# A change to a kernel

A Trainium2 kernel in raw Bass. Each change is traced through the code before it is run; then its result is given, and at the end why.

## The inputs

From the reference program:

~~~python
D_MODEL = 1024
BATCH = 1
SEQ = 256
DEPTH = 2
DEC_BATCH = 8
DEC_SEQ = 8
PAST_LEN = 1024
PAGE_SIZE = 128
D_MIX = D_MODEL
D_A = D_MIX // 2
H_A = 4
DV_A = D_A // H_A
DQK_A = DV_A // 2
D_B = D_MIX - D_A
H_B = 4
DK_B = D_B // H_B
DV_B = D_B // H_B
CONV_W = 4
CHUNK = 64
Q_BLOCK = 128
D_FF = 2816
N_EXPERTS = 8
TOP_K = 2
D_FF_E = 2816
ALPHA = (2 * DEPTH) ** 0.25
BETA_INIT = (8 * DEPTH) ** -0.25
LN_EPS = 1e-5
N_DENSE = (DEPTH + 1) // 2
N_MOE = DEPTH // 2
A_Q = 2 * H_A * DQK_A
A_K = 2 * H_A * DQK_A
A_V = H_A * DV_A
B_QKV = 3 * D_B
B_BETA = H_B
B_DECAY = H_B
B_GATE = D_B
D_IN = A_Q + A_K + A_V + B_QKV + B_BETA + B_DECAY + B_GATE
SPLIT_IDX = (A_Q, A_Q + A_K, A_Q + A_K + A_V, A_Q + A_K + A_V + B_QKV,
             A_Q + A_K + A_V + B_QKV + B_BETA, A_Q + A_K + A_V + B_QKV + B_BETA + B_DECAY)
kernel_name = 'hymba_diffattn_gdn_deepnorm_adaln_step'
~~~

The reference program's inputs, by name, type and shape:

~~~text
x_prompt: float32 [1, 256, 1024]
x_sample: float32 [8, 8, 1024]
cache_k: float32 [2, 80, 128, 4, 128]
cache_v: float32 [2, 80, 128, 4, 128]
state_conv: float32 [2, 8, 3, 1536]
state_delta: float32 [2, 8, 4, 128, 128]
page_table: int32 [8, 8]
c_prompt: float32 [1, 1024]
c_sample: float32 [8, 1024]
w_in: float32 [2, 1024, 3592]
w_out: float32 [2, 1024, 1024]
lam_params: float32 [2, 4, 64]
subln_a: float32 [2, 128]
conv_w: float32 [2, 4, 1536]
a_log: float32 [2, 4]
dt_bias: float32 [2, 4]
norm_b: float32 [2, 128]
ada_w: float32 [2, 1024, 6144]
ada_b: float32 [2, 6144]
ln1_g: float32 [2, 1024]
ln1_b: float32 [2, 1024]
ln2_g: float32 [2, 1024]
ln2_b: float32 [2, 1024]
dense_w_up: float32 [1, 1024, 5632]
dense_w_down: float32 [1, 2816, 1024]
moe_router: float32 [1, 1024, 8]
moe_router_b: float32 [1, 8]
moe_w_up: float32 [1, 8, 1024, 5632]
moe_w_down: float32 [1, 8, 2816, 1024]
~~~

## The kernel

This version passes the check below. Parts that the changes do not touch are left out, as marked.

~~~python
from contextlib import ExitStack
import math
import numpy as np
import concourse.bass as bass
from concourse import mybir
ALU = mybir.AluOpType
ACT = mybir.ActivationFunctionType
AX = mybir.AxisListType
F32 = mybir.dt.float32
I32 = mybir.dt.int32
P = 128
D = 1024
KT = D // P
# ... lines 14 to 16 left out
NS = NSEQ * DSEQ
NTOK = SEQ + NS
DEPTH = 2
# ... lines 20 to 27 left out
NE = 8
# ... lines 29 to 31 left out
ALPHA = (2 * DEPTH) ** 0.25
LN_EPS = 1e-5
NEG = -1e30
LAM_INIT = [0.8 - 0.6 * math.exp(-0.3 * l) for l in range(DEPTH)]
SLOPE = [2.0 ** (-8.0 * (h + 1) / H) for h in range(H)]
LEVELS = [1, 2, 4, 8, 16, 32, 64]
TILES = [(0, 128), (128, 128), (256, 64)]
RING = 6
CH = 256
ADA_W = 2 * D
ADA_LATE = 2 * KT
WIN_COLS = [0, 256, 512, 768] + [1536 + 256 * j for j in range(6)] + [3080, 3336]
N_WIN = len(WIN_COLS)
N_VO = [6 + ADA_LATE + KT, 6 + ADA_LATE]
UP = FF // CH
DN_ROWS = [(0, 8), (8, 8), (16, 6)]
MLP_CH = 2 * UP + 4 * len(DN_ROWS)
MLP_POS = 36
POS_WIN = [KT, KT + N_WIN + N_VO[0] + MLP_POS]
POS_VO = [p + N_WIN for p in POS_WIN]
POS_MLP = [p + n for p, n in zip(POS_VO, N_VO)]
POS_ADA = [p + 2 for p in POS_VO]
POS_NEXT = POS_ADA[0] + ADA_LATE
POS_WO = [p - 4 for p in POS_MLP]
C_ID, C_TRI, C_TRIS, C_SAME, C_LEV = 0, 128, 256, 320, 384
C_SEQM = C_LEV + 7 * 128
C_LOW = C_SEQM + 8
C_ROW = C_LOW + 64
C_IOTA = C_ROW + 3
C_GRP = C_IOTA + NTOK
# ... lines 62 to 68 stand in the diff
BGROUPS = [(512 * c, 512) for c in range(5)] + [(2560, 256)]
STAGES = [(0, 5, 6), (1, 4, 7), (2, 3)]
N_ST = len(STAGES)
ST_POS = [0, 108, 216]
XN = 512
BLOCKS = XN // P
LAYOUTS = [[((0, 224), (224, 32), (256, 32)), ((0, 320), (320, 32), (352, 32)),
            ((0, 224), (320, 128), (224, 96)), ((0, 320), (320, 96), (416, 96))],
           [((0, 224), (256, 64), (224, 32)), ((0, 320), (320, 64), (384, 32)), ((0, 224), (320, 128), (224, 96))],
           [((0, 96), (96, 96)), ((0, 128), (128, 128)), ((0, 224), (224, 160))]]
PARTS = [[(64, 2, 0, 0), (32, 4, 64, 64)], [(64, 2, 128, 0), (32, 4, 96, 64)]]
TALL = [[(0, 128, 0), (128, 96, 2)], [(0, 32, 0), (32, 128, 2)]]
SIDE = 36
def up_turn(x, j):
    return 6 * (j // 2) + j % 2 if x == 0 else 6 * (j // 4) + 2 + j % 4
def down_turn(x, d):
    return 72 + up_turn(x, d)
def columns(segments):
    return max(c0 + n for c0, n in segments)
def blocks_of(segments):
    n = columns(segments)
    return [min(P, n - b) for b in range(0, n, P)]
def groups_of(n):
    return P // n if n in (32, 64) else 1
def row_pieces(c0, n):
    reach = {0: 128, 32: 32, 64: 64, 96: 32}
    out, at = [], 0
    while at < n:
        d = (c0 + at) % P
        m = min(reach[d], reach[at % P], n - at)
        out.append(((c0 + at) // P, d, at, m))
        at += m
    return out
def constant_tables():
    c = np.zeros((P, NC), np.float32)
    j, i = np.arange(P)[:, None], np.arange(P)[None, :]
    c[:, C_ID:C_ID + P] = j == i
    c[:, C_TRI:C_TRI + P] = j <= i
    js, is_ = j[:NS], i[:, :NS]
    c[:NS, C_TRIS:C_TRIS + NS] = (js <= is_) & (js // DSEQ == is_ // DSEQ)
    c[:NS, C_SAME:C_SAME + NS] = js // DSEQ == is_ // DSEQ
    for n, s in enumerate(LEVELS):
        c[:, C_LEV + n * P:C_LEV + (n + 1) * P] = (i // (2 * s) == j // (2 * s)) & (i % (2 * s) >= s) & (j % (2 * s) < s)
    c[:NS, C_SEQM:C_SEQM + 8] = np.arange(NS)[:, None] // DSEQ == np.arange(8)[None, :]
    e, f = np.arange(8)[:, None], np.arange(8)[None, :]
    c[:, C_LOW:C_LOW + 64] = (f < e).astype(np.float32).reshape(1, 64)
    row = np.arange(P)
    rh, ra, rm, rt = row // 32, (row // 16) % 2, (row // 8) % 2, row % 8
    c[:, C_ROW] = [SLOPE[h] for h in rh]
    c[:, C_ROW + 1] = rm == 0
    c[:, C_ROW + 2] = rm == 1
    c[:, C_GRP:C_GRP + 9] = (row % 32)[:, None] == np.arange(9)[None, :]
    for a in range(2):
# ... lines 122 to 128 stand in the diff
        dp[:, qt] = np.where(q >= k, k - q, NEG)
    ds = (np.arange(PAST)[None, :] - (PAST + rt[:, None])).astype(np.float32)
    dn = np.full((P, NPAIR, NS), NEG, np.float32)
    for i in range(NPAIR):
        for u in range(NS):
            seen = (2 * i + ra == u // DSEQ) & (u % DSEQ <= rt)
            dn[:, i, u] = np.where(seen, u % DSEQ - rt, NEG)
    return c, dp.reshape(P, 2 * SEQ), ds, dn.reshape(P, NPAIR * NS)
REGION = 12544
ARENA = 3 * 512 + 4 * P + 2 * SEQ + PAST + NPAIR * NS + DEPTH * 256 + 12 * 27 + 3 * 512
class Chain:
    def __init__(self, eng, sem):
        self.eng, self.sem, self.n, self.extra, self.start = eng, sem, 0, 0, 0
    def __call__(self, ins):
        self.n += 1
        ins.then_inc(self.sem, 1)
        self.eng.wait_ge(self.sem, self.extra + self.n)
    def loop(self, reg, per):
        self.extra, self.start = reg * per, self.n
    def done(self, per, times):
        assert self.n - self.start == per, (self.n - self.start, per)
        self.extra, self.n = 0, self.start + per * times
def trunk_kernel(nc, x_p, x_s, cache_k, cache_v, st_conv, st_delta, ptab, c_p, c_s, w_in, w_out, lam_p,
                 subln, conv_w, a_log, dt_bias, norm_b, ada_w, ada_b, ln1_g, ln1_b, ln2_g, ln2_b,
                 dw_up, dw_dn, m_r, m_rb, mw_up, mw_dn, t_c, t_dp, t_ds, t_dn,
                 y_p, y_s, k_p, v_p, cv_p, dl_p, k_s, v_s, cv_s, dl_s):
    with ExitStack() as ctx:
# ... lines 156 to 159 left out
        ps = ctx.enter_context(nc.psum_tensor("ps", [P, 8, 512], F32))
# ... lines 161 to 173 left out
        mod = sb("mod", [P, DEPTH, 48, 9])
# ... lines 175 to 185 left out
        lamb = piece(DEPTH * 256).rearrange("p (l n) -> p l n", l=DEPTH)
# ... lines 187 to 190 left out
        C = sb("C", [P, NC])
# ... lines 192 to 196 left out
        wba = sb("wba", [P, DEPTH * KT + 3, 8])
        wr = sb("wr", [P, KT + 3, NE])
        small = sb("small", [P, 128])
        route = sb("route", [P, 3, 3, NE + 1])
        cls = sb("cls", [P, NE], I32)
        order = sb("order", [P, NE], I32)
        lamw = sb("lamw", [P, 8])
        lamc = sb("lamc", [P, DEPTH, 2])
        adt = sb("adt", [P, 2, DEPTH, H])
        brb = sb("brb", [P, NE])
        pt_sb = sb("pt_sb", [1, NSEQ * NPG], I32)
        rowb = mixT[:, :, :].rearrange("p k t -> p (k t)")[0:27, 0:3 * 512]
        ctmp = sb("ctmp", [P, 2, NTOK])
# ... lines 210 to 231 left out
        Gb1, bbs1, DT, LT, QK1, X1, PP1, XT1, qd1, rT, rr, vn, kd1, s2, oG, sG = [g4() for _ in range(16)]
# ... lines 233 to 239 left out
        Gb0, bbs0, QK0, XT0, kd0, LM0, X0, PP0 = [g4() for _ in range(8)]
# ... lines 241 to 248 left out
        hrow = cut(3 * D).rearrange("p (a n) -> p a n", a=3)
# ... lines 250 to 252 left out
        Sel, SelG = [cut(3 * XN).rearrange("p (a t) -> p a t", a=3) for _ in range(2)]
# ... lines 254 to 258 left out
        silS, ffr = [piece(512) for _ in range(2)]
# ... lines 260 to 265 left out
        ident = C[:, C_ID:C_ID + P]
        tri = C[:, C_TRI:C_TRI + P]
# ... lines 268 to 293 left out
        s_narc = sem("narrow_products")
# ... lines 295 to 333 left out
        s_sO = sem("s_out")
# ... lines 335 to 374 left out
        s_hr = sem("h_rows")
        s_sel = sem("experts_chosen")
        s_pos = sem("slots_counted")
        s_route = sem("routing_ready")
# ... lines 379 to 395 left out
        s_fa = sem("expert_summed")
# ... lines 397 to 400 left out
        s_out = sem("outputs_stored")
# ... lines 402 to 422 left out
        def by_code(eng, i, code):
            c = eng.value_load(cls[0:1, i:i + 1], min_val=0, max_val=8)
# ... lines 425 to 437 left out
        def tables(sp):
# ... lines 439 to 441 left out
            ld(C[:], t_c)
            ld(xrow[:, 0:2, :], x_p[0].rearrange("(a p) n -> p a n", p=P))
            ld(xrow[0:NS, 2, :], x_s.rearrange("s t n -> (s t) n"))
            for l in range(DEPTH):
                ld(lamb[:, l, :], lam_p[l:l + 1].rearrange("o a b -> o (a b)").to_broadcast([P, 256]))
# ... lines 447 to 454 left out
        def late_tables(sp):
# ... lines 456 to 461 left out
            for l in range(DEPTH):
                ld_late(wba[:, l * KT:(l + 1) * KT, :], w_in[l][:, 3072:3080].rearrange("(k p) n -> p k n", p=P))
                ld_late(adt[:, 0, l, :], a_log[l:l + 1, :].to_broadcast([P, H]))
                ld_late(adt[:, 1, l, :], dt_bias[l:l + 1, :].to_broadcast([P, H]))
            ld_late(wr[:, 0:KT, :], m_r[0].rearrange("(k p) n -> p k n", p=P))
            ld_late(brb[:], m_rb[0:1, :].to_broadcast([P, NE]))
        N_TABLES, N_LATE = 16 * 15, 16 * 11
        @block.sync
        def _(sp):
# ... lines 471 to 497 left out
            for l in range(DEPTH):
# ... lines 499 to 516 left out
                else:
                    sp.wait_ge(s_mB, 3 * l)
                    sp.wait_ge(s_out, 16 * 8 * l)
# ... lines 520 to 535 left out
                else:
                    sp.wait_ge(s_route, 1)
                    for i, ranks in enumerate(STAGES):
                        ids = [sp.value_load(order[0:1, r:r + 1], min_val=0, max_val=NE - 1) for r in ranks]
# ... lines 540 to 573 left out
        def _(pool):
# ... lines 575 to 582 left out
            nc.gpsimd.memset(wba[:, DEPTH * KT:, :], 0.0).then_inc(s_ones, 1)
            nc.gpsimd.memset(wr[:, KT:, :], 0.0).then_inc(s_ones, 1)
            pool.wait_ge(s_pt, 16)
            def store(dst, src):
                pool.dma_start(dst, src).then_inc(s_out, 16)
            for l in range(DEPTH):
                if l > 0:
                    pool.wait_ge(s_mB, 3 * l)
                    pool.wait_ge(s_out, 16 * 8 * l)
# ... lines 592 to 595 left out
                        if not isinstance(s, int) or s > 0 or l > 0:
                            pool.wait_ge(s_kt, 64 * l + s * NPG + p - 7)
                        if isinstance(s, int) and s == 0 and p == 4:
                            pool.wait_ge(s_va, 2 * (l + 1))
                        pool.dma_start(key_slot(p), cache_k[l, bass.ds(pg, 1)].rearrange("o k h d -> (o k) (h d)")
                                       ).then_inc(s_kf[p], 16)
                pages(0)
                with pool.Fori(1, NSEQ) as s:
                    pages(s)
                numbers = [pool.value_load(pt_sb[0:1, bass.ds((NSEQ - 1) * NPG + p, 1)], min_val=0, max_val=NPOOL - 1) for p in range(NPG)]
                for p, pg in enumerate(numbers):
                    pool.wait_ge(s_kt, 64 * l + 57 + p)
                    pool.dma_start(key_slot(p), cache_v[l, bass.ds(pg, 1)].rearrange("o k h d -> (o k) (h d)")).then_inc(s_kf[p], 16)
                pool.wait_ge(s_va, 2 * (l + 1))
                store(v_p[l, 0].rearrange("(a p) h d -> p a (h d)", p=P), va[:, 0:2, :])
                store(v_s[l].rearrange("s t h d -> (s t) (h d)"), va[0:NS, 2, :])
                pool.wait_ge(s_kst, l + 1)
                store(k_p[l, 0].rearrange("(a p) h d -> p a (h d)", p=P), kst[:, 0:2, :])
                store(k_s[l].rearrange("s t h d -> (s t) (h d)"), kst[0:NS, 2, :])
                pool.wait_ge(s_tailc, l + 1)
                store(cv_p[l, 0], rowb[0:3, :])
                store(cv_s[l].rearrange("s r n -> (s r) n"), rowb[3:27, :])
                pool.wait_ge(s_gSc, 34 * l + 1)
                pool.dma_start(Ss, st_delta[l].rearrange("s h k v -> k s h v")).then_inc(s_S0, 16)
                pool.wait_ge(s_gSc, 34 * l + 2)
                store(dl_p[l, 0].rearrange("h k v -> k h v"), Sp[:])
                pool.wait_ge(s_gSc, 34 * l + 34)
# ... lines 623 to 628 stand in the diff
            pool.wait_ge(s_out, 16 * 18)
        @block.tensor
        def _(pe):
            mm, tr = nc.tensor.matmul, nc.tensor.transpose
            def ln_mean(n, ks):
                for k in ks:
                    pe.wait_ge(s_lnin, KT * n + k + 1)
                    m = mm(ps[:, 0, 0:NTOK], mean1[:], xT[:, k, :], start=(k == 0), stop=(k == KT - 1))
                    if k == KT - 1:
                        m.then_inc(s_mean, 1)
            def ln(n, k0=0):
                ln_mean(n, range(k0, KT))
                for k in range(KT):
                    if k % 2 == 0:
                        pe.wait_ge(s_sq, 4 * n + k // 2 + 1)
                    m = mm(ps[:, 1, 0:NTOK], mean1[:], sq[:, k, :], start=(k == 0), stop=(k == KT - 1))
                m.then_inc(s_mean, 1)
            def take(pos, e=0):
                pe.wait_ge(*full(pos, e))
                return chunk(pos)
            def fill(n, b):
                for _ in range(n):
                    mm(ps[:, b, 0:P], onesm[:], mean1[:], start=True, stop=True)
            def two_tiles(w, b, rhs, n=NTOK, nk=KT, first=True, last=True):
                for o in range(2):
                    for k in range(nk):
                        m = mm(ps[:, b + o, 0:n], w[:, k, o * P:(o + 1) * P], rhs[:, k, 0:n],
# ... lines 656 to 663 left out
            def narrow_rows(n, b):
                pe.wait_ge(s_narc, n + 1)
                for t, (c0, nt) in enumerate(TILES):
                    m = mm(ps[0:nt, b, 8 * t:8 * t + 8], lnv[:, c0:c0 + nt], C[:, C_GRP:C_GRP + 8], start=True, stop=True)
                return m
            def h_ready(m):
                fill(14, 3)
# ... lines 671 to 697 left out
            def pack(segs, i):
                N = columns(segs)
                pe.wait_ge(s_prep, i + 1)
                for k in range(KT):
                    pe.wait_ge(s_fa, KT * i + k + 1)
                    for t in range(3):
                        m = mm(ps[:, k, 0:N], hrow[:, t, k * P:(k + 1) * P], Sel[:, t, 0:N], start=(t == 0), stop=(t == 2))
# ... lines 705 to 734 left out
            def small_up(segs, j, i):
                g, j = j // 8, j % 24
                c0, M = segs[1 + g // 3]
                G = groups_of(M)
# ... lines 739 to 774 left out
            def turn_small(segs, g, i):
                G = groups_of(segs[1 + g // 3][1])
# ... lines 777 to 804 left out
            def down_small(segs, d, i):
                e, d = d // 12, d % 12
                M = segs[1 + e][1]
                G = groups_of(M)
# ... lines 809 to 880 left out
            def two_experts(segs, i):
                n_act, n_dve = 2 * i, 3 * i
                pack(segs, i)
                for x in range(2):
                    c0, n = segs[x]
                    for j in range(24):
# ... lines 887 to 900 left out
                        for kk in range(2):
# ... lines 902 to 904 left out
                            if n == 96:
                                for M, G, t0, _ in PARTS[x]:
# ... lines 907 to 918 left out
                    for d in range(12):
# ... lines 920 to 929 left out
                        for ff_ in range(nf):
                            f = f0 + ff_
                            if n == 96:
                                for M, G, _, o in PARTS[x]:
# ... lines 934 to 952 left out
            fill(24, 7)
# ... lines 954 to 984 left out
            for l in range(DEPTH):
# ... lines 986 to 1025 left out
                for b in range(4):
# ... lines 1027 to 1031 left out
                    if b == 3:
                        fill(2, 3)
                    for o in range(2):
                        m = mm(ps[:, 6 - 2 * (b % 2) + o, 0:NTOK], onesm[:], ctmp[:, o, :], start=True, stop=True)
                    m.then_inc(s_l2s, 1)
                units = [(h, qt) for h in range(H) for qt in range(2)]
                def scores(u):
                    h, qt = units[u]
                    nk = P * (qt + 1)
                    if u == 0:
                        fill(8, 3)
# ... lines 1043 to 1134 left out
                def turn_out(i):
                    g = NPAIR * l + i
                    for a in range(2):
                        pe.wait_ge(s_ob, 2 * g + a + 1)
                        m = mm(ps[:, 6, 32 * a:32 * (a + 1)], ob[:, a, :], C[:, C_PAIR + 32 * a:C_PAIR + 32 * (a + 1)],
# ... lines 1140 to 1168 left out
                fill(12, 7)
                pe.wait_ge(s_bt, l + 1)
                pe.wait_ge(s_l2d, 4 * (l + 1))
                def prepare(T):
# ... lines 1173 to 1178 left out
                    for h in range(H):
                        mm(ps[:, 1, h * P:h * P + nt], gcol[:, h:h + 1].to_broadcast([nt, P]), triT, start=True, stop=True)
                    for h in range(H):
                        m = mm(ps[:, 2, h * P:h * P + nt], bcol[:, h:h + 1].to_broadcast([nt, P]), ident[0:nt, 0:nt],
# ... lines 1183 to 1193 left out
                def levels(tiles):
                    nt, w = P, len(tiles)
                    for v in range(7):
                        for x, T in enumerate(tiles):
                            i0 = 17 * l + w * v + x
                            LM_, X_ = c3(PREP[T][8], nt), c3(PREP[T][9], nt)
                            if v == 0:
                                X_ = ident.rearrange("p (o t) -> p o t", o=1).to_broadcast([P, H, P])
                                if x == 1:
                                    fill(16, 7)
# ... lines 1204 to 1211 left out
                        if 1 <= v <= H:
# ... lines 1213 to 1216 left out
                            mm(ps[:, 4 + g % 2, 0:NTOK], onesm[:], ctmp[:, g % 2, :], start=True, stop=True).then_inc(s_os, 1)
# ... lines 1218 to 1231 left out
                def sample_gates():
                    triT, same = C[0:NS, C_TRIS:C_TRIS + NS], C[0:NS, C_SAME:C_SAME + NS]
                    mm(ps[0:NS, 5, 0:4], triT, small[0:NS, 32:36], start=True, stop=True)
                    mm(ps[0:NS, 5, 4:8], same, small[0:NS, 32:36], start=True, stop=True)
                    for h in range(H):
                        mm(half(0, h, P), small[0:NS, 32 + h:33 + h].to_broadcast([NS, P]), triT, start=True, stop=True)
                    for h in range(H):
                        m = mm(half(0, H + h, P), small[0:NS, 44 + h:45 + h].to_broadcast([NS, P]), ident[0:NS, 0:NS], start=True, stop=True)
# ... lines 1240 to 1250 left out
                def sample_level(v, which):
                    i0, i1 = 17 * l + 14 + v, 14 * l + 12 + v - 1
                    LM_, X_, XT_, PP_ = [c3(PREP[2][i], NS)[0:NS] for i in (8, 9, 3, 10)]
                    if which == 1:
                        if v == 0:
                            X_ = ident.rearrange("p (o t) -> p o t", o=1).to_broadcast([P, H, P])[0:NS, :, 0:NS]
# ... lines 1257 to 1307 left out
                def meanwhile(ks, n):
# ... lines 1309 to 1311 left out
                    if l or not ks:
                        fill(n, 6)
                def all_outputs():
# ... lines 1315 to 1348 left out
                    for h in range(H):
                        for b in range(2):
                            m = mm(ps[:, 3, h * P + 64 * b:h * P + 64 * b + 64], Rsb[:, 512 * b + h * P:512 * b + (h + 1) * P],
                                   C[:, C_KQ:C_KQ + 64], start=True, stop=True)
# ... lines 1353 to 1359 left out
                    fill(2, 1)
# ... lines 1361 to 1379 left out
                fill(20, 7)
# ... lines 1381 to 1386 left out
                fill(10, 0)
                pe.wait_ge(s_mB, 3 * (l + 1))
                pe.wait_ge(s_mA, H * (l + 1))
                for c in range(4):
                    if c == 1:
                        pe.wait_ge(s_gSc, 34 * l + 34)
                    w = take(POS_WO[l] + c)
                    two_tiles(w, 2 * c, mixT).then_inc(s_chunk, 1)
                    if c:
                        ln_mean(4 * l + 1, (2 * c - 2, 2 * c - 1))
                ln(4 * l + 1, 6)
                ln(4 * l + 2)
                h_ready(2 * l + 1)
                if l == 0:
                    dense()
                else:
                    narrow(wr, 7)
                    narrow_rows(DEPTH, 6).then_inc(s_rt, 1)
                    for t, (c0, nt) in enumerate(TILES):
                        for k in range(KT):
                            m = tr(ps[0:nt, 2 * t + k // 4, (k % 4) * P:(k % 4 + 1) * P], hT[:, k, c0:c0 + nt], ident)
                    m.then_inc(s_hrT, 1)
                    pe.wait_ge(s_sel, 1)
                    for t, (c0, nt) in enumerate(TILES):
                        for u in range(t + 1):
                            nu = TILES[u][1]
                            mm(ps[0:nt, 7, 8 * t:8 * t + 8], onesm[0:nu, 0:nt] if u < t else tri[0:nt, 0:nt], route[0:nu, 0, u, 0:NE],
                               start=(u == 0), stop=(u == t))
# ... lines 1415 to 1420 stand in the diff
                        by_code(pe, i, lambda segs: (three_experts if i < 2 else two_experts)(segs, i))
                ln(4 * l + 3, 6 if l == 0 else 0)
            pe.wait_ge(s_lnin, KT * 8 + KT)
            for t, (c0, nt) in enumerate(TILES):
                for k in range(KT):
                    m = tr(ps[0:nt, 2 * t + k // 4, (k % 4) * P:(k % 4 + 1) * P], xT[:, k, c0:c0 + nt], ident)
                m.then_inc(s_yT, 1)
        @block.scalar
        def _(act):
            A = nc.scalar.activation
            link = Chain(act, s_ca)
            def ln_exp_table():
                nc.scalar.preload_act_table_set("natural_log_exp_and_others")
            def ln_stats(n):
                for p in range(4):
                    act.wait_ge(s_xc, 4 * n + p + 1)
                    A(sq[:, 2 * p:2 * p + 2, :], xc[:, 2 * p:2 * p + 2, :], ACT.Square).then_inc(s_sq, 1)
                act.wait_ge(s_mean, 2 * n + 2)
                link(A(lnv[:], ps[:, 1, 0:NTOK], ACT.Ln, bias=cols[:, 0:1]))
                A(rstd[:, 0, :], lnv[:], ACT.Exp, scale=-0.5).then_inc(s_rstd, 1)
            def ln_mod(n, l, half):
                if n > 0:
                    ln_stats(n)
                act.wait_ge(*mods(l, half))
                for k in range(KT):
                    act.wait_ge(s_xn, 4 * n + k // 2 + 1)
                    A(hT[:, k, 0:SEQ], xc[:, k, 0:SEQ], ACT.Identity, scale=mod[:, l, 24 * half + 8 + k, 0:1],
# ... lines 1448 to 1474 left out
            for l in range(DEPTH):
# ... lines 1476 to 1484 left out
                def conv_silu(f):
                    act.wait_ge(s_conv, 12 * l + f + 1)
                    A(pB[:, f, 0:NTOK], ctmp[:, f % 2, :], ACT.Silu).then_inc(s_csil, 1)
# ... lines 1488 to 1508 left out
                for b in range(5):
                    if b < 4:
                        if b >= 1:
                            act.wait_ge(s_l2s, 4 * l + b)
                        A(ctmp[:], pB[:, 2 * b:2 * b + 2, 0:NTOK], ACT.Square).then_inc(s_l2q, 1)
# ... lines 1514 to 1602 left out
                def square_out(h):
                    if h >= 2:
                        act.wait_ge(s_os, H * l + h - 1)
                    A(ctmp[:, h % 2, :], oA[:, h, :], ACT.Square).then_inc(s_oq, 1)
# ... lines 1607 to 1611 left out
                def decays(T):
# ... lines 1613 to 1615 left out
                    G = c3(ps[:, 1, :], nt) if T < 2 else ps[:, 0, 0:256].rearrange("p (h t) -> p h t", h=H)
# ... lines 1617 to 1738 left out
                def silu_small(segs, g, i):
                    M = segs[1 + g // 3][1]
# ... lines 1741 to 1750 left out
                def turn_small(segs, g, i):
                    M = segs[1 + g // 3][1]
# ... lines 1753 to 1783 left out
                def two_experts(segs, i):
                    pack(segs, i)
                    for x in range(2):
# ... lines 1787 to 1807 left out
                        if n == 96:
                            M, G, t0, _ = PARTS[x][0]
# ... lines 1810 to 1825 left out
                act.wait_ge(s_out, 16 * (8 * l + 6))
                if l == 0:
                    silu(POS_MLP[0], 0, 0, NTOK, True)
                else:
                    act.wait_ge(s_out, 16 * 8 * DEPTH)
                    act.wait_ge(s_hrT, 1)
                    for t, (c0, nt) in enumerate(TILES):
                        A(hrow[0:nt, t, :].rearrange("p (a n) -> p a n", a=2), ps[0:nt, 2 * t:2 * t + 2, :], ACT.Copy).then_inc(s_hr, 1)
                    act.wait_ge(s_rtm, 1)
                    A(small[:, 72:96], small[:, 72:96], ACT.Exp).then_inc(s_rte, 1)
                    act.wait_ge(s_route, 2)
                    for i in range(N_ST):
# ... lines 1838 to 1844 left out
        def _(dve):
            V = nc.vector
            link = Chain(dve, s_cd)
            def ln(n):
                dve.wait_ge(s_mean, 2 * n + 1)
                for p in range(4):
                    V.tensor_tensor(xc[:, 2 * p:2 * p + 2, :], xT[:, 2 * p:2 * p + 2, :],
                                    ps[:, 0:1, 0:NTOK].to_broadcast([P, 2, NTOK]), ALU.subtract).then_inc(s_xc, 1)
                dve.wait_ge(s_rstd, n + 1)
                for p in range(4):
                    V.tensor_tensor(xc[:, 2 * p:2 * p + 2, :], xc[:, 2 * p:2 * p + 2, :],
                                    rstd[:, 0:1, :].to_broadcast([P, 2, NTOK]), ALU.mult).then_inc(s_xn, 1)
            def seqs(t):
                return t.rearrange("p k (s r) -> p k s r", r=DSEQ)
            def per_seq(l, f0, nf):
                m = mod[:, l, f0:f0 + nf, 1:9].rearrange("p k (s o) -> p k s o", o=1)
                return m.to_broadcast([P, nf, NSEQ, DSEQ])
            def ln_mod(n, l, half):
# ... lines 1863 to 1867 left out
                V.tensor_tensor(seqs(hT[:, :, SEQ:]), seqs(hT[:, :, SEQ:]), per_seq(l, 24 * half, 8), ALU.add).then_inc(s_hs, 1)
                V.tensor_scalar(xT[:], xT[:], ALPHA, None, ALU.mult).then_inc(s_xa, 1)
            def residual(src, k0, l, half):
# ... lines 1871 to 1873 left out
                for o in range(2):
                    V.scalar_tensor_tensor(out=xT[:, k0 + o, 0:SEQ], in0=src[:, o, 0:SEQ], scalar=mod[:, l, g0 + o, 0:1],
                                           in1=xT[:, k0 + o, 0:SEQ], op0=ALU.mult, op1=ALU.add)
                t = seqs(ctmp[:, :, 0:NS])
                dve.wait_ge(s_lnin, KT * (4 * l + 2 * half + 1) + k0)
                link(V.tensor_tensor(t, seqs(src[:, :, SEQ:NTOK]), per_seq(l, g0, 2), ALU.mult))
                V.tensor_tensor(xT[:, k0:k0 + 2, SEQ:], xT[:, k0:k0 + 2, SEQ:], ctmp[:, :, 0:NS], ALU.add).then_inc(s_lnin, 2)
# ... lines 1881 to 1884 left out
            def mod_add(l, q, bank):
                dve.wait_ge(s_adT, 3 * l + q + 1)
                for h in range(2):
                    f = 16 * q + 8 * h
                    V.scalar_tensor_tensor(out=mod[:, l, f:f + 8, :], in0=ps[:, bank, 72 * h:72 * h + 72].rearrange("p (f j) -> p f j", j=9),
                                           scalar=1.0 if (q, h) in ((0, 1), (2, 0)) else 0.0,
                                           in1=vecT[:, 0, 48 * l + f:48 * l + f + 8].rearrange("p (f o) -> p f o", o=1).to_broadcast([P, 8, 9]),
                                           op0=ALU.add, op1=ALU.add).then_inc(s_modev, 1)
            ln(0)
            for l in range(DEPTH):
                for a in range(2):
                    link(V.tensor_tensor(ctmp[:, 0, 0:64], lamb[:, l, 128 * a:128 * a + 64], lamb[:, l, 128 * a + 64:128 * a + 128], ALU.mult))
                    m = V.tensor_reduce(lamw[:, a:a + 1], ctmp[:, 0, 0:64], AX.X, ALU.add)
# ... lines 1898 to 1902 left out
                link(V.tensor_scalar(lamc[:, l, 0:1], lamw[:, 4:5], -LAM_INIT[l], None, ALU.add))
                link(V.scalar_tensor_tensor(out=lamc[:, l, 1:2], in0=C[:, C_ROW + 2:C_ROW + 3], scalar=lamc[:, l, 0:1],
                                            in1=C[:, C_ROW + 1:C_ROW + 2], op0=ALU.mult, op1=ALU.add))
# ... lines 1906 to 1913 left out
                for f in range(12):
# ... lines 1915 to 1918 left out
                    out_s = ctmp[:, f % 2, SEQ:].rearrange("p (s r) -> p s r", r=DSEQ)
                    out_p = ctmp[:, f % 2, 0:SEQ]
# ... lines 1921 to 1923 left out
                    for i in range(1, CW):
                        m = V.scalar_tensor_tensor(out=out_p, in0=pB[:, f, i:i + SEQ], scalar=wc(i), in1=out_p, op0=ALU.mult, op1=ALU.add)
                        m = V.scalar_tensor_tensor(out=out_s, in0=smp[:, :, i:i + DSEQ], scalar=wc(i), in1=out_s, op0=ALU.mult, op1=ALU.add)
# ... lines 1927 to 1930 left out
                V.tensor_copy(lnv[:], ps[:, 6, 0:NTOK]).then_inc(s_narc, 1)
# ... lines 1932 to 1938 left out
                bc3 = lambda t: t.rearrange("p (o e) -> p o e", o=1).to_broadcast([P, 3, H])
                link(V.tensor_tensor(u, ba[:, :, 4:8], bc3(adt[:, 1, l, :]), ALU.add))
# ... lines 1941 to 1961 left out
                link(V.tensor_scalar(small[:, 36:48], small[:, 36:48], 1.0, None, ALU.add))
                link(V.reciprocal(small[:, 36:48], small[:, 36:48]))
                link(V.scalar_tensor_tensor(out=small[:, 24:36], in0=small[:, 24:36], scalar=0.0, in1=small[:, 48:60],
                                            op0=ALU.max, op1=ALU.add))
                link(V.tensor_tensor(u, u, bc3(small[:, 60:64]), ALU.mult))
                V.tensor_scalar(small[:, 24:36], small[:, 24:36], -1.0, None, ALU.mult).then_inc(s_bt, 1)
                def p_max(uu):
# ... lines 1969 to 1973 left out
                    for m_ in range(2):
                        m = V.scalar_tensor_tensor(out=scb[:, uu % 2, 512 * m_:512 * m_ + nk], in0=dP[:, qt, 0:nk], scalar=SLOPE[h],
                                                   in1=ps[:, 2 * (uu % 2) + m_, 0:nk], op0=ALU.mult, op1=ALU.add)
                    link(m)
                    V.tensor_reduce(small[:, 100 + 4 * (uu % 2):102 + 4 * (uu % 2)],
                                    scb[:, uu % 2, 0:1024].rearrange("p (a n) -> p a n", a=2)[:, :, 0:nk],
                                    AX.X, ALU.max, negate=True).then_inc(s_pM, 1)
                def p_probs(uu):
# ... lines 1982 to 1988 left out
                    V.scalar_tensor_tensor(out=p1, in0=p2, scalar=small[:, b + 1:b + 2], in1=p1, op0=ALU.mult, op1=ALU.add).then_inc(s_pA, 1)
# ... lines 1990 to 1997 left out
                def pair(i):
# ... lines 1999 to 2002 left out
                    link(V.scalar_tensor_tensor(out=scb[:, 0, 0:512], in0=dS[:, 0:512], scalar=C[:, C_ROW:C_ROW + 1],
                                                in1=ps[:, 2, :], op0=ALU.mult, op1=ALU.add))
                    V.tensor_reduce(small[:, 109:110], scb[:, 0, 0:512], AX.X, ALU.max, negate=True)
                    dve.wait_ge(s_sS, g + 1)
                    V.scalar_tensor_tensor(out=scb[:, 0, 512:PAST], in0=dS[:, 512:PAST], scalar=C[:, C_ROW:C_ROW + 1],
                                           in1=ps[:, 3, :], op0=ALU.mult, op1=ALU.add)
                    link(V.scalar_tensor_tensor(out=scb[:, 0, PAST:PAST + NS], in0=dN[:, bass.ds(i, 1), :].rearrange("p o n -> p (o n)"),
                                                scalar=C[:, C_ROW:C_ROW + 1], in1=ps[:, 4, 0:NS], op0=ALU.mult, op1=ALU.add))
                    link(V.tensor_reduce(small[:, 108:109], scb[:, 0, 512:], AX.X, ALU.max, negate=True))
# ... lines 2012 to 2032 left out
                if l > 0:
                    dve.wait_ge(s_out, 16 * 8 * l)
                V.memset(Sp[:], 0.0)
                def level_mask(T, v):
                    nt = TILES[T][1]
                    lm = C[0:nt, C_LEV + v * P:C_LEV + v * P + nt].rearrange("p (o t) -> p o t", o=1).to_broadcast([nt, H, nt])
# ... lines 2039 to 2059 left out
                def first_masks(T):
# ... lines 2061 to 2063 left out
                    mask = (C[0:nt, C_TRIS:C_TRIS + nt] if T == 2 else tri).rearrange("p (o t) -> p o t", o=1).to_broadcast([nt, H, nt])
# ... lines 2065 to 2073 left out
                    idb = ident[0:nt, 0:nt].rearrange("p (o t) -> p o t", o=1).to_broadcast([nt, H, nt])
# ... lines 2075 to 2078 left out
                def level_update(T, v, lev, i0, i1):
                    nt = TILES[T][1]
                    X_, XT_ = c3(PREP[T][9], nt)[0:nt], c3(PREP[T][3], nt)[0:nt]
                    if v == 0:
                        idb = ident[0:nt, 0:nt].rearrange("p (o t) -> p o t", o=1).to_broadcast([nt, H, nt])
# ... lines 2084 to 2115 left out
                def prompt_state(T):
# ... lines 2117 to 2119 left out
                    for h in range(H):
                        m = V.scalar_tensor_tensor(out=Sp[:, h, :], in0=Sp[:, h, :], scalar=c3(PREP[T][0], nt)[:, h, nt - 1:nt],
                                                   in1=ps[:, 3, h * P:(h + 1) * P], op0=ALU.mult, op1=ALU.add)
# ... lines 2123 to 2130 left out
                def sample_states():
                    nt = NS
                    def masked_keys(h):
                        for half in range(2):
                            m = V.tensor_tensor(kdm[h % 2][half].rearrange("p (s k) -> p s k", s=4),
                                                c3(kd2, P)[:, h:h + 1, :].to_broadcast([P, 4, P]),
                                                C[:, C_SEQM + 4 * half:C_SEQM + 4 * half + 4].rearrange("p (s o) -> p s o", o=1).to_broadcast([P, 4, P]),
# ... lines 2138 to 2144 left out
                    V.tensor_tensor(c3(oG, nt), c3(ps[:, 4, :], nt), c3(qd2, nt), ALU.add).then_inc(s_goa, 1)
                    if l == 0:
                        mod_add(1, 0, 7)
                    for h in range(H):
                        dve.wait_ge(s_gS, 6 * l + 3 + h)
                        for s in range(NSEQ):
                            V.scalar_tensor_tensor(out=Ss[:, s, h, :], in0=Ss[:, s, h, :], scalar=c3(Gb2, nt)[:, h, 8 * s + 7:8 * s + 8],
                                                   in1=ps[:, (5, 2)[h % 2] + s // 4, (s % 4) * P:(s % 4 + 1) * P], op0=ALU.mult, op1=ALU.add
# ... lines 2153 to 2159 left out
                dve.wait_ge(s_out, 16 * (8 * l + 6))
# ... lines 2161 to 2195 left out
                def select(segs, ids, table, what):
                    for t in range(3):
                        for (c0, n), e in zip(segs, ids):
                            col = lambda w: route[:, w, t, bass.ds(e, 1)]
                            m = V.tensor_scalar(table[:, t, c0:c0 + n], C[:, C_IOTA:C_IOTA + n], col(2), col(what), ALU.is_equal, ALU.mult)
                    return m
                def ranked(i):
                    return [dve.value_load(order[0:1, r:r + 1], min_val=0, max_val=NE - 1) for r in STAGES[i]]
                def prepare_stage(i):
                    ids = ranked(i)
                    by_code(dve, i, lambda segs: select(segs, ids, Sel, 0).then_inc(s_prep, 1))
# ... lines 2207 to 2226 left out
                def ff_small(segs, g, i):
                    M = segs[1 + g // 3][1]
# ... lines 2229 to 2238 left out
                def small_rows(segs, e, i):
                    c0, M = segs[1 + e]
                    G = groups_of(M)
# ... lines 2242 to 2267 left out
                def two_experts(segs, i, ids):
                    select(segs, ids, SelG, 1).then_inc(s_prepg, 1)
                    for x in range(2):
# ... lines 2271 to 2284 left out
                                                    ps[:, 4:4 + nt // 2, :].rearrange("p b (u n) -> p (b u) n", u=2)[:, :, 0:n], ALU.mult)
                            m.then_inc(s_sf, 1)
                        dve.wait_ge(*moe_done(i, SIDE * x + 35))
                        if n == 96:
                            M, G, t0, _ = PARTS[x][1]
                            for g in range(G):
                                m = V.tensor_copy(frow[t0 % P:t0 % P + M, t0 // P, 256 * g:256 * (g + 1)], ps[M * g:M * (g + 1), 5, 0:256])
                        elif n == P:
                            m = V.tensor_copy(frow[:, x, 512:1024], ps[:, 5, :])
                        else:
                            r0, nr, b = TALL[x][1]
                            t0 = segs[x][0] + r0
                            m = V.tensor_copy(frow[t0 % P:t0 % P + nr, t0 // P, :].rearrange("p (b n) -> p b n", b=2), ps[0:nr, b:b + 2, :])
                        m.then_inc(s_fb, 1)
                def stage(i):
                    if i + 1 < N_ST:
                        dve.wait_ge(s_xeT, KT * (i + 1))
                        prepare_stage(i + 1)
                    ids = ranked(i)
                    by_code(dve, i, lambda segs: (three_experts if i < 2 else two_experts)(segs, i, ids))
                    for k in range(KT):
                        dve.wait_ge(s_cb, KT * i + k + 1)
                        dve.wait_ge(s_fa, KT * (i + 1))
                        V.tensor_tensor(mixT[:, k, :], mixT[:, k, :], ps[:, k, 0:NTOK], ALU.add).then_inc(s_fa, 1)
                if l == 0:
                    swiglu(POS_MLP[0], 0, 0, NTOK, range(UP))
                    for d in range(4):
# ... lines 2312 to 2385 stand in the diff
                    for d in range(4):
                        residual(mixT[:, 2 * d:2 * d + 2, :], 2 * d, l, 1)
                ln(4 * l + 3)
_INS = ['x_prompt', 'x_sample', 'cache_k', 'cache_v', 'state_conv', 'state_delta', 'page_table', 'c_prompt', 'c_sample',
        'w_in', 'w_out', 'lam_params', 'subln_a', 'conv_w', 'a_log', 'dt_bias', 'norm_b', 'ada_w', 'ada_b',
        'ln1_g', 'ln1_b', 'ln2_g', 'ln2_b', 'dense_w_up', 'dense_w_down', 'moe_router', 'moe_router_b', 'moe_w_up', 'moe_w_down']
_OUTS = [(1, SEQ, D), (NSEQ, DSEQ, D), (DEPTH, 1, SEQ, H, P), (DEPTH, 1, SEQ, H, P), (DEPTH, 1, 3, 1536), (DEPTH, 1, H, P, P),
         (DEPTH, NSEQ, DSEQ, H, P), (DEPTH, NSEQ, DSEQ, H, P), (DEPTH, NSEQ, 3, 1536), (DEPTH, NSEQ, H, P, P)]
def kernel(**inputs):
    import concourse.bacc as _bacc
    from concourse.bass_utils import run_bass_kernel_spmd as _run
    nc = _bacc.Bacc("TRN2", target_bir_lowering=False, num_devices=1)
    arrays, args = {}, []
    host = [(n, np.ascontiguousarray(inputs[n])) for n in _INS]
    host += list(zip(("table_c", "table_dp", "table_ds", "table_dn"), constant_tables()))
    for name, a in host:
        arrays[f"in_{name}_dram"] = a
        args.append(nc.dram_tensor(f"in_{name}_dram", a.shape, mybir.dt.from_np(a.dtype), kind="ExternalInput").ap())
    for i, shape in enumerate(_OUTS):
        args.append(nc.dram_tensor(f"out_{i}_dram", shape, F32, kind="ExternalOutput").ap())
    trunk_kernel(nc, *args)
    r = _run(nc, [arrays], core_ids=[0])
    return tuple(r.results[0][f"out_{i}_dram"] for i in range(len(_OUTS)))
~~~

## The check

Each version is built for the chip and then run in the instruction-level simulator with its race detector on. The run must end, and the outputs must be finite and agree with the reference within bounds. A version can fail by a data race, a semaphore race, a deadlock, NaN or inf, wrong values, a read of memory that it has not written, or a refusal by the build. The simulator fills memory that was never written with NaN and refuses most reads of bytes that still belong to an earlier tile.

## Change 1, to the kernel above

~~~diff
--- before.py
+++ after.py
@@ -62,7 +62,9 @@
 C_PAIR = C_GRP + 9
 C_KQ = C_PAIR + 64
 C_QV = C_KQ + 64
-NC = C_QV + 8
+C_LIM = C_QV + 17
+C_ADD = C_LIM + 9
+NC = C_ADD + 9
 NPAIR = NSEQ // 2
 LEAD = 4
 GROUPS = [(0, 1024), (1024, 1024), (2048, 768)]
@@ -122,7 +124,10 @@
         c[:, C_PAIR + 32 * a:C_PAIR + 32 * (a + 1)] = (ra == a)[:, None] & ((8 * rh + rt)[:, None] == np.arange(32)[None, :])
     c[:, C_KQ:C_KQ + 64] = (row % 32 < 16)[:, None] & ((32 * ((row // 8) % 2) + 8 * rh + rt)[:, None] == np.arange(64)[None, :])
     c[:, C_IOTA:C_IOTA + NTOK] = np.arange(1, NTOK + 1)[None, :]
-    c[:, C_QV:C_QV + 8] = np.arange(8)
+    limits = [(0, 224, 1), (5, 32, 2), (5, 32, 0), (1, 224, 1), (4, 64, 2), (7, 32, 2), (2, 96, 1), (2, 128, 1), (2, 128, 0)]
+    c[:, C_QV:C_QV + 17] = list(range(8)) + [r for r, _, _ in limits]
+    c[:, C_LIM:C_LIM + 9] = [n for _, n, _ in limits]
+    c[:, C_ADD:C_ADD + 9] = [w for _, _, w in limits]
     dp = np.full((P, 2, SEQ), NEG, np.float32)
     for qt in range(2):
         q, k = qt * P + np.arange(P)[:, None], np.arange(SEQ)[None, :]
@@ -623,6 +628,9 @@
                 store(dl_s[l].rearrange("s h k v -> k s h v"), Ss)
             pool.wait_ge(s_chunk, POS_WO[1] + 4)
             nc.gpsimd.memset(mixT[:], 0.0).then_inc(s_fa, KT)
+            pool.wait_ge(s_fa, KT)
+            pool.wait_ge(s_out, 16 * 8 * DEPTH)
+            nc.gpsimd.memset(hrow[64:P, 2, :], 0.0).then_inc(s_hr, 1)
             pool.wait_ge(s_y, 3)
             store(y_p[0].rearrange("(a p) n -> p a n", p=P), yrow[:, 0:2, :])
             store(y_s.rearrange("s t n -> (s t) n"), yrow[0:NS, 2, :])
@@ -1415,6 +1423,7 @@
                     for u, (c0, nu) in enumerate(TILES):
                         m = mm(ps[:, 7, 24:32], onesm[0:nu, :], route[0:nu, 0, u, 0:NE], start=(u == 0), stop=(u == 2))
                     m.then_inc(s_pos, 1)
+                    fill(24, 6)
                     pe.wait_ge(s_hr, 4)
                     pe.wait_ge(s_route, 2)
                     for i in range(N_ST):
@@ -2312,74 +2321,69 @@
                         dve.wait_ge(s_chunk, POS_MLP[0] + 2 * UP + 3 * d + 3)
                         residual(ps[:, 2 * d:2 * d + 2, :], 2 * d, l, 1)
                 else:
+                    V.memset(route[:], 0.0)
+                    V.memset(small[:, 64:96], 0.0)
                     dve.wait_ge(s_nar, DEPTH + 1)
                     V.tensor_copy(lnv[:], ps[:, 7, 0:NTOK]).then_inc(s_narc, 1)
+                    dve.wait_ge(s_narc, DEPTH + 1)
                     dve.wait_ge(s_rt, 1)
                     lg = small[:, 72:96].rearrange("p (t e) -> p t e", e=8)
-                    V.memset(route[:], 0.0)
-                    link(V.memset(small[:, 64:96], 0.0))
                     V.tensor_tensor(lg[:, 0:2, :], ps[:, 6, 0:16].rearrange("p (t e) -> p t e", e=8),
                                     brb[:].rearrange("p (o e) -> p o e", o=1).to_broadcast([P, 2, 8]), ALU.add)
                     link(V.tensor_tensor(small[0:NS, 88:96], ps[0:NS, 6, 16:24], brb[0:NS, :], ALU.add))
                     sel = route[:, 0, :, 0:NE]
-                    pw = ctmp[:, 0, 0:64].rearrange("p (i j) -> p i j", i=8)
-                    pw2 = ctmp[:, 1, 0:64].rearrange("p (i j) -> p i j", i=8)
-                    low = C[:, C_LOW:C_LOW + 64].rearrange("p (i j) -> p i j", i=8)
-                    for t in range(3):
-                        lj = lg[:, t:t + 1, :].to_broadcast([P, 8, 8])
-                        li = small[:, 72 + 8 * t:80 + 8 * t].rearrange("p (i o) -> p i o", o=1).to_broadcast([P, 8, 8])
-                        V.tensor_tensor(pw, lj, li, ALU.is_equal)
-                        link(V.tensor_tensor(pw2, lj, li, ALU.is_gt))
-                        link(V.tensor_tensor(pw, pw, low, ALU.mult))
-                        link(V.tensor_tensor(pw, pw, pw2, ALU.add))
-                        link(V.tensor_reduce(sel[:, t, :], pw, AX.X, ALU.add))
+                    pw3 = ctmp[:, 0, 0:192].rearrange("p (t i j) -> p t i j", t=3, i=8)
+                    pw4 = ctmp[:, 1, 0:192].rearrange("p (t i j) -> p t i j", t=3, i=8)
+                    low = C[:, C_LOW:C_LOW + 64]
+                    lj = small[:, 72:96].rearrange("p (t o e) -> p t o e", t=3, o=1).to_broadcast([P, 3, 8, 8])
+                    li = small[:, 72:96].rearrange("p (t e o) -> p t e o", t=3, o=1).to_broadcast([P, 3, 8, 8])
+                    V.tensor_tensor(pw3, lj, li, ALU.is_equal)
+                    link(V.tensor_tensor(pw4, lj, li, ALU.is_gt))
+                    link(V.tensor_tensor(pw3, pw3, low.rearrange("p (o i j) -> p o i j", o=1, i=8).to_broadcast([P, 3, 8, 8]), ALU.mult))
+                    link(V.tensor_tensor(pw3, pw3, pw4, ALU.add))
+                    link(V.tensor_reduce(sel, pw3, AX.X, ALU.add))
                     V.tensor_scalar(sel, sel, 2.0, None, ALU.is_lt).then_inc(s_sel, 1)
                     dve.wait_ge(s_sel, 1)
                     link(V.tensor_reduce(small[:, 64:67], lg, AX.X, ALU.max))
                     mx = small[:, 64:67].rearrange("p (t o) -> p t o", o=1).to_broadcast([P, 3, 8])
                     V.tensor_tensor(lg, lg, mx, ALU.subtract).then_inc(s_rtm, 1)
+                    dve.wait_ge(s_pos, 1)
+                    link(V.tensor_copy(small[:, 0:8], ps[:, 7, 24:32]))
+                    pw = ctmp[:, 0, 0:64].rearrange("p (i j) -> p i j", i=8)
+                    pw2 = ctmp[:, 1, 0:64].rearrange("p (i j) -> p i j", i=8)
+                    pick = ctmp[:, 1, 64:64 + 17 * 8].rearrange("p (i j) -> p i j", j=8)
+                    worth = ctmp[:, 0, 64:64 + 17 * 8].rearrange("p (i j) -> p i j", j=8)
+                    cnt = small[:, 0:8].rearrange("p (o e) -> p o e", o=1).to_broadcast([P, 8, 8])
+                    cnt9 = small[:, 0:8].rearrange("p (o e) -> p o e", o=1).to_broadcast([P, 9, 8])
+                    own = small[:, 0:8].rearrange("p (e o) -> p e o", o=1).to_broadcast([P, 8, 8])
+                    V.tensor_tensor(pw, cnt, own, ALU.is_equal)
+                    link(V.tensor_tensor(pw2, cnt, own, ALU.is_gt))
+                    link(V.tensor_tensor(pw, pw, low.rearrange("p (i j) -> p i j", i=8), ALU.mult))
+                    link(V.tensor_tensor(pw, pw, pw2, ALU.add))
+                    link(V.tensor_reduce(small[:, 8:16], pw, AX.X, ALU.add))
+                    V.tensor_copy(route[:, 2, 0:2, 0:NE], ps[:, 7, 0:16].rearrange("p (t e) -> p t e", e=8))
+                    rank = small[:, 8:16].rearrange("p (o e) -> p o e", o=1).to_broadcast([P, 17, 8])
+                    place = C[:, C_QV:C_QV + 17].rearrange("p (q o) -> p q o", o=1).to_broadcast([P, 17, 8])
+                    number = C[:, C_IOTA:C_IOTA + 8].rearrange("p (o e) -> p o e", o=1).to_broadcast([P, 8, 8])
+                    link(V.tensor_tensor(pick, rank, place, ALU.is_equal))
+                    V.tensor_tensor(worth[:, 0:8, :], pick[:, 0:8, :], number, ALU.mult)
+                    link(V.tensor_tensor(worth[:, 8:17, :], pick[:, 8:17, :], cnt9, ALU.mult))
+                    link(V.tensor_reduce(small[:, 16:33], worth, AX.X, ALU.add))
+                    V.tensor_scalar(order[:], small[:, 16:24], -1.0, None, ALU.add).then_inc(s_route, 1)
+                    link(V.tensor_tensor(small[:, 33:42], small[:, 24:33], C[:, C_LIM:C_LIM + 9], ALU.is_gt))
+                    link(V.tensor_tensor(small[:, 33:42], small[:, 33:42], C[:, C_ADD:C_ADD + 9], ALU.mult))
+                    link(V.tensor_reduce(small[:, 48:51], small[:, 33:42].rearrange("p (i j) -> p i j", i=N_ST), AX.X, ALU.add))
+                    V.tensor_copy(cls[:, 0:N_ST], small[:, 48:51]).then_inc(s_route, 1)
+                    V.tensor_copy(route[0:NS, 2, 2, 0:NE], ps[0:NS, 7, 16:24])
+                    dve.wait_ge(s_out, 16 * 8 * DEPTH)
+                    dve.wait_ge(s_fa, KT)
+                    dve.wait_ge(s_route, 2)
+                    prepare_stage(0)
                     dve.wait_ge(s_rte, 1)
                     link(V.tensor_tensor(lg, lg, sel, ALU.mult))
                     link(V.tensor_reduce(small[:, 64:67], lg, AX.X, ALU.add))
                     link(V.reciprocal(small[:, 64:67], small[:, 64:67]))
                     link(V.tensor_tensor(route[:, 1, :, 0:NE], lg, mx, ALU.mult))
-                    dve.wait_ge(s_pos, 1)
-                    V.tensor_copy(route[:, 2, 0:2, 0:NE], ps[:, 7, 0:16].rearrange("p (t e) -> p t e", e=8))
-                    V.tensor_copy(route[0:NS, 2, 2, 0:NE], ps[0:NS, 7, 16:24])
-                    link(V.tensor_copy(small[:, 0:8], ps[:, 7, 24:32]))
-                    cnt = small[:, 0:8].rearrange("p (o e) -> p o e", o=1).to_broadcast([P, 8, 8])
-                    own = small[:, 0:8].rearrange("p (e o) -> p e o", o=1).to_broadcast([P, 8, 8])
-                    V.tensor_tensor(pw, cnt, own, ALU.is_equal)
-                    link(V.tensor_tensor(pw2, cnt, own, ALU.is_gt))
-                    link(V.tensor_tensor(pw, pw, low, ALU.mult))
-                    link(V.tensor_tensor(pw, pw, pw2, ALU.add))
-                    link(V.tensor_reduce(small[:, 8:16], pw, AX.X, ALU.add))
-                    rank = small[:, 8:16].rearrange("p (o e) -> p o e", o=1).to_broadcast([P, 8, 8])
-                    place = C[:, C_QV:C_QV + 8].rearrange("p (q o) -> p q o", o=1).to_broadcast([P, 8, 8])
-                    number = C[:, C_IOTA:C_IOTA + 8].rearrange("p (o e) -> p o e", o=1).to_broadcast([P, 8, 8])
-                    link(V.tensor_tensor(pw, rank, place, ALU.is_equal))
-                    link(V.tensor_tensor(pw2, pw, number, ALU.mult))
-                    link(V.tensor_reduce(small[:, 16:24], pw2, AX.X, ALU.add))
-                    V.tensor_scalar(order[:], small[:, 16:24], -1.0, None, ALU.add).then_inc(s_route, 1)
-                    link(V.tensor_tensor(pw2, pw, cnt, ALU.mult))
-                    link(V.tensor_reduce(small[:, 24:32], pw2, AX.X, ALU.add))
-                    over = lambda o, r, lim, w: V.tensor_scalar(small[:, 32 + o:33 + o], small[:, 24 + r:25 + r], float(lim), float(w), ALU.is_gt, ALU.mult)
-                    over(0, 0, 224, 1)
-                    over(1, 5, 32, 2)
-                    over(2, 5, 32, 0)
-                    over(3, 1, 224, 1)
-                    over(4, 4, 64, 2)
-                    over(5, 7, 32, 2)
-                    over(6, 2, 96, 1)
-                    over(7, 2, 128, 1)
-                    link(over(8, 2, 128, 0))
-                    link(V.tensor_reduce(small[:, 48:51], small[:, 32:41].rearrange("p (i j) -> p i j", i=N_ST), AX.X, ALU.add))
-                    V.tensor_copy(cls[:, 0:N_ST], small[:, 48:51]).then_inc(s_route, 1)
-                    dve.wait_ge(s_out, 16 * 8 * DEPTH)
-                    V.memset(hrow[64:P, 2, :], 0.0).then_inc(s_hr, 1)
-                    dve.wait_ge(s_fa, KT)
-                    dve.wait_ge(s_route, 2)
-                    prepare_stage(0)
                     for i in range(N_ST):
                         stage(i)
                     dve.wait_ge(s_fa, KT * (N_ST + 1))
~~~

### Trace

**Step 1. The diff in order.**
- Constants: `C_QV` grows from 8 to 17 columns, and `C_LIM` and `C_ADD` add 9 each, so `NC` rises by 27 columns (108 bytes per partition of `C`).
- Table builder: a 9-row `limits` list fills the three column groups.
- Pool: after the `mixT` memset come waits on `s_fa` and `s_out`, then the memset of `hrow[64:P, 2, :]` with `s_hr` +1.
- PE: `fill(24, 6)` writes PSUM bank 6 after the `s_pos` matmuls.
- DVE: the memsets of `route` and `small[:, 64:96]` move up and lose their `link`, and `wait_ge(s_narc, DEPTH + 1)` is added.
- DVE: the three per-tile comparisons become one set over `[P, 3, 8, 8]` in `ctmp`.
- DVE: counting, ordering and class code moves ahead of the `s_rte` wait. `pick` and `worth` are new, `over` becomes table operands, the two `route[..., 2, ...]` copies move apart, and `prepare_stage(0)` moves ahead of the softmax tail.

**Step 2. Constants.** The old calls were `(0,224,1) (5,32,2) (5,32,0) (1,224,1) (4,64,2) (7,32,2) (2,96,1) (2,128,1) (2,128,0)`, and `limits` lists the same nine in the same order. `C_QV` holds 0..7 and then the nine ranks, 17 values. `C_LIM` starts at +17, `C_ADD` at +26, and `NC` is +35. Both the table and the tile use `NC`. The values agree.

**Step 3. Pool's `hrow` memset.** Does `s_hr` still reach 4? ACT gives three increments and Pool one, and `pe.wait_ge(s_hr, 4)` needs all four. `s_fa` reaches 8 only through Pool's own `then_inc(s_fa, KT)`, since DVE's increments follow a wait for `KT * (i + 1)`. `s_out` at 256 counts 8 stores for each of 2 layers, all issued earlier on this queue. No cycle arises. ACT writes rows 0..63 of slot 2 and Pool rows 64..127, so those are disjoint. Earlier occupants of the region: `s_chunk` at `POS_WO[1] + 4` follows the PE's waits on `s_mB`, `s_mA` and `s_gSc`. The full overlay list is left out, so no conflict can be shown here.

**Step 4. `fill(24, 6)`.** Can it overwrite logits that are still being read? DVE reads `ps[:, 6, 0:16]` and `ps[0:NS, 6, 16:24]`, the second through `link`. `s_sel` is incremented by a later DVE instruction, and PE passes `pe.wait_ge(s_sel, 1)` before the fill. The transposes occupy banks 2t to 2t+1, that is 0..5, so ACT does not read bank 6. The next printed writer of bank 6 is `pack`, on PE itself. Closed by the `s_sel` wait.

**Step 5. Moved memsets.** `small[:, 72:96]` is zeroed and later written with logits. After the memsets comes the `lnv` copy with `s_narc`, and DVE waits for its third increment (n = 0, 1, 2). The Trainium skill describes the Vector queue as strict FIFO, and the kernel's own `link` idiom lets a later instruction's completion cover unlinked ones before it. `wait_ge(s_narc, 3)` therefore stands in for the removed `link`.

**Step 6. The four-dimensional operands.** Are three free dimensions legal for `tensor_tensor`? `per_seq` gives `[P, nf, NSEQ, DSEQ]` with steps 9, 1 and 0 in the unchanged `ln_mod`, the same rank. `pw3` and `pw4` span 192 of 320 columns. `lj` has steps 8, 0, 1, `li` 8, 1, 0, and `low` 0, 8, 1. Each of the four later operations is linked before its result is read, and `sel` is covered by `dve.wait_ge(s_sel, 1)`. The arithmetic equals three passes of the old loop.

**Step 7. Ordering code.** `pw` and `pw2` use columns 0..63; `worth` and `pick` use 64..199 of rows 0 and 1. Nothing overlaps. `small`: counts 0..7, ranks 8..15, sums 16..32, products 33..41, class sums 48..50. ACT's Exp touches 72..95 meanwhile, so it is disjoint. `worth[:, 0:8]` is unlinked, but the linked second half follows it before the reduce. `order` is covered by `s_route` 1 and `cls` by `s_route` 2. The values are right.

**Step 8. The position copies.** In the removed code both `route[..., 2, ...]` copies came before `link(V.tensor_copy(small[:, 0:8], ...))`, so that wait covered them. Now `V.tensor_copy(route[:, 2, 0:2, 0:NE], ...)` is followed by `link(V.tensor_tensor(pick, ...))`, which covers tiles 0 and 1. The third copy stands elsewhere:

`V.tensor_copy(cls[:, 0:N_ST], small[:, 48:51]).then_inc(s_route, 1)`
`V.tensor_copy(route[0:NS, 2, 2, 0:NE], ps[0:NS, 7, 16:24])`

It carries no increment. Which wait covers it before `prepare_stage(0)`? `s_out` ≥ 256 is met by DMA stores. `s_fa` ≥ 8 is met by Pool's memset. `s_route` ≥ 2 is met by the `cls` copy, the instruction just before it. None depends on the third copy's completion.

**Step 9. The reader.** `prepare_stage(0)` calls `select(segs, ids, Sel, 0)`. For t = 0 and t = 1 it reads settled positions. For t = 2, `col(2)` is `route[:, 2, 2, bass.ds(e, 1)]`, a pointer scalar over 128 partitions, whose rows 0..63 are the bytes that copy writes. Between them stand the waits of step 8, register loads of `order` and `cls`, and the unlinked t = 0 and t = 1 `tensor_scalar` calls; stage 0 has three ranks, so about six. `s_prep` rises only on the last call.

**Step 10. Does the engine's own order suffice?** The Trainium skill's VectorE page says the drain between Vector operations does not make a same-engine read-after-write safe, and names a `[P,1]` scalar operand as a stale case. It also reports that one intervening operation removed the staleness, so the values on silicon might come out right. That is a timing observation, not a semaphore order. The kernel's `link` calls and self-waits such as `dve.wait_ge(s_sel, 1)` treat such pairs as needing a wait. The race detector can find nothing ordering this write before that read. `by_code`'s middle is partly left out, but the branch work printed in it is `value_load(cls...)`, which does not name the copy.

**Step 11. Remaining places.** The softmax tail after `prepare_stage(0)` is linked, and `route[:, 1]` is complete before `stage(0)`'s `SelG`. PE's later write to bank 7 in `pack` waits for `s_prep`, which follows the copy on DVE. No cycle or second fault appears.

**Step 12. Forecast.** The routing values are equivalent and the moved waits mostly hold. The one hole is the last-tile position copy, issued after the increment that the following wait counts, and read as a pointer scalar with no wait on its completion. The pair exists on every schedule, so a data race on `route[0:NS, 2, 2, :]` is expected to be reported first. The remaining doubt is whether the detector counts this same-engine pair, given the operations in between.

Verdict before the run: it fails with a data race (chance of passing: 17 in 100).

### Result

The version failed with a data race.

~~~text
RaceCondition: Single-core race (core 0)
READ(route) without proper synchronization with prior op WRITE(route) which is DVE instruction #949, but this READ is only synchronized with DVE instructions through #948.
Prior Instruction I-26914 : DVE TensorCopy out=[dt.float32@route_set+72:[[81, 64], [1, 8]]] in=[dt.float32@ps_set+3600:[[4096, 64], [1, 8]]] 
Current Instruction I-27028 : DVE TensorScalarPtr out=[dt.float32@region_set+9216:[[12544, 128], [1, 224]]] in=[dt.float32@C_set+1355:[[1847, 128], [1, 224]], dt.float32@route_set:R[DVE_tmp_27033][[81, 128], [1, 1]], dt.float32@route_set:R[DVE_tmp_27039][[81, 128], [1, 1]]] op0=AluOpType.is_equal reverse0=False op1=AluOpType.mult reverse1=False apply_transpose=False is_tensor_scalar_addr=False is_scalar_tensor_tensor=False is_tensor_tensor_scan=False negate_second_output=False 
~~~

## Trying a fix

Step 8 found this fault. The write, DVE instruction #949, is the unlinked copy into `route[0:NS, 2, 2, 0:NE]`; the wait on `s_route` covers only #948, the `cls` copy. The `TensorScalarPtr` is `select` from step 9. Putting the copy ahead of the `cls` copy lets the `s_route` wait cover it.

~~~diff
--- before.py
+++ after.py
@@ -2374,6 +2374,6 @@
                     link(V.tensor_tensor(small[:, 33:42], small[:, 33:42], C[:, C_ADD:C_ADD + 9], ALU.mult))
                     link(V.tensor_reduce(small[:, 48:51], small[:, 33:42].rearrange("p (i j) -> p i j", i=N_ST), AX.X, ALU.add))
+                    V.tensor_copy(route[0:NS, 2, 2, 0:NE], ps[0:NS, 7, 16:24])
                     V.tensor_copy(cls[:, 0:N_ST], small[:, 48:51]).then_inc(s_route, 1)
-                    V.tensor_copy(route[0:NS, 2, 2, 0:NE], ps[0:NS, 7, 16:24])
                     dve.wait_ge(s_out, 16 * 8 * DEPTH)
                     dve.wait_ge(s_fa, KT)
~~~

The copy now precedes the `cls` copy on the same engine, so `dve.wait_ge(s_route, 2)` covers both before `prepare_stage(0)` reads the slot positions. No semaphore count, space total or operand changes, and the copy still follows `s_pos`. The remaining risk is a second fault hidden by the first, chiefly in the early `hrow` memset on Pool, whose overlays are partly left out, or in the softmax tail now running after `prepare_stage(0)`. Chance of passing: 84 in 100.

The patched version passed the check.

The pass confirms that the position copy lacked a counted completion; it does not show what a chip does, as the patched version was not run on one. The patch cures the fault and adds no wait. The change keeps all its parts; the `cls` copy only queues behind one more copy. Placing the moved copy beside that for tiles 0 and 1, ahead of the linked `pick` comparison, would also serve.

## Why change 1 failed

The deciding rule, from the code's `link` idiom and the check's report, is that a DVE read of what an earlier DVE instruction wrote needs an explicit drain between them or a wait which only a completion at or after the writer meets. Before the change, the later `link(V.tensor_copy(small[:, 0:8], ...))` protected these lines.

On a chip the harm is unclear. The VectorE page says the drain does not make such a read safe and names a `[P,1]` scalar operand as stale, but also that one intervening DVE op removes this; here the t = 0 and t = 1 selections intervene. Not run.

The trace in hindsight. The forecast was right. Steps 8 to 10 decided it, and they hold. The result settles step 12's doubt: the detector does count this same-engine pair despite the operations between. Step 3 rests on the left-out overlay list for `hrow`, and step 10 partly on the left-out middle of `by_code`. The patched version keeps the Pool memset and `fill(24, 6)`, so the pass bears out steps 3 and 4, for the simulator only.

To carry over. When a Vector write without its own increment is moved, find the next counted completion at or after its new place and check that a wait on it, or on a later one of that engine, precedes the first read; a write placed just after the last increment before a wait is not covered by that wait.
